# A change to a kernel

A Trainium2 kernel in raw Bass. Each change is traced through the code before it is run; then its result is given, and at the end why.

## The inputs

From the reference program:

~~~python
D_MODEL = 1024
BATCH = 1
SEQ = 1024
DEPTH = 2
N_A_LAYERS = DEPTH // 2
N_B_LAYERS = DEPTH - N_A_LAYERS
POOL_WINDOWS = (2, 4, 8, 16)
N_POOL_GROUPS = len(POOL_WINDOWS)
POOL_GROUP = D_MODEL // N_POOL_GROUPS
HEAD_DIM = 64
N_HEADS = D_MODEL // HEAD_DIM
N_KV_HEADS = 4
GQA_GROUP = N_HEADS // N_KV_HEADS
WINDOW = 128
BLOCK = 128
ROPE_THETA = 10000.0
D_FF = ((8 * D_MODEL + 3 * 256 - 1) // (3 * 256)) * 256
PLE_DIM = 256
RMS_EPS = 1e-6
NEG_INF = -1e30
kernel_name = "yoco_pool_swa_sink_hybrid"
_drawn_inputs = setup_inputs
def setup_inputs(seed: int = 0) -> dict:
    key = jax.random.key(seed)
    ks = jax.random.split(key, 20)
    f32 = jnp.float32
    def nrm(k, shape, fan_in):
        return jax.random.normal(k, shape, f32) * (fan_in ** -0.5)
    def gain(k, shape):
        return 1.0 + 0.05 * jax.random.normal(k, shape, f32)
    return {
        "x": jax.random.normal(ks[0], (BATCH, SEQ, D_MODEL), f32),
        "p": jax.random.normal(ks[1], (DEPTH, BATCH, SEQ, PLE_DIM), f32),
        "mix_pre_g": gain(ks[2], (DEPTH, D_MODEL)),
        "mix_post_g": gain(ks[3], (DEPTH, D_MODEL)),
        "ffn_pre_g": gain(ks[4], (DEPTH, D_MODEL)),
        "ffn_post_g": gain(ks[5], (DEPTH, D_MODEL)),
        "pool_w": nrm(ks[6], (N_A_LAYERS, N_POOL_GROUPS, POOL_GROUP, POOL_GROUP), POOL_GROUP),
        "pool_scale": 1.0 + 0.1 * jax.random.normal(ks[7], (N_A_LAYERS, D_MODEL), f32),
        "kv_norm_g": gain(ks[8], (D_MODEL,)),
        "w_k": nrm(ks[9], (D_MODEL, N_KV_HEADS * HEAD_DIM), D_MODEL),
        "w_v": nrm(ks[10], (D_MODEL, N_KV_HEADS * HEAD_DIM), D_MODEL),
        "w_q": nrm(ks[11], (N_B_LAYERS, D_MODEL, N_HEADS * HEAD_DIM), D_MODEL),
        "w_o": nrm(ks[12], (N_B_LAYERS, N_HEADS * HEAD_DIM, D_MODEL), N_HEADS * HEAD_DIM),
        "sinks": 0.5 * jax.random.normal(ks[13], (N_B_LAYERS, N_HEADS), f32),
        "w_ff_gate": nrm(ks[14], (DEPTH, D_MODEL, D_FF), D_MODEL),
        "w_ff_up": nrm(ks[15], (DEPTH, D_MODEL, D_FF), D_MODEL),
        "w_ff_down": nrm(ks[16], (DEPTH, D_FF, D_MODEL), D_FF),
        "ple_norm_g": gain(ks[17], (DEPTH, D_MODEL)),
        "w_ple_gate": nrm(ks[18], (DEPTH, D_MODEL, D_MODEL), D_MODEL),
        "w_ple_proj": nrm(ks[19], (DEPTH, PLE_DIM, D_MODEL), PLE_DIM),
    }
def setup_inputs(seed=0):
    import zlib
    import numpy as np
    out = dict(_drawn_inputs(seed))
    spreads = {}
    factors = {'sinks': 8.0, 'ple_norm_g': 6.444}
    for name, (base, spread) in spreads.items():
        noise = np.random.default_rng([zlib.crc32(name.encode()), seed]).standard_normal(out[name].shape)
        drawn = base * np.exp(spread * noise) if base else spread * noise
        out[name] = __import__('jax').numpy.asarray(drawn.astype(out[name].dtype))
    for name, factor in factors.items():
        out[name] = (out[name] * factor).astype(out[name].dtype)
    return out
~~~

## The kernel

This version passes the check below. Parts that the changes do not touch are left out, as marked.

~~~python
from contextlib import ExitStack
import numpy as np
import concourse.bass as bass
from concourse import mybir
P = 128
F32 = mybir.dt.float32
F32R = mybir.dt.float32r
BF16 = mybir.dt.bfloat16
ALU = mybir.AluOpType
ACT = mybir.ActivationFunctionType
AX = mybir.AxisListType
D = 1024
# ... lines 13 to 23 left out
D_FF = 2816
GROUP = 256
GROUPS = D_FF // GROUP
# ... lines 27 to 29 left out
SLOTS = 6
ORDER = ("A11", "S3", "S2", "A12", "S1", "A22", "S4")
ORDER_FIRST = ("A11", "A12", "S3", "S2", "S1", "A22", "S4")
def constants():
    s, t = np.arange(P)[:, None], np.arange(P)[None, :]
    first, inner, before = [], [], []
# ... lines 36 to 57 left out
def trunk(nc, I, out):
    ctx = ExitStack()
    with ctx:
# ... lines 61 to 63 left out
        def sem_c(name):
            s = sem(name)
            credited.append(s)
            return s
        families, rounds = {}, {}
        class Phase:
            def __init__(self, *events, count=PAIRS):
                self.base = {}
                for e in events:
                    if e not in families:
                        families[e], rounds[e] = [sem_c(f"{e}{p}") for p in range(2)], 0
# ... lines 75 to 107 left out
        Z = region("Z", 186 * KIB,
# ... lines 109 to 112 left out
                   at(24, ("a11_hi", FORM, F32R), ("a11_lo", FORM, F32R), ("a12_hi", FORM, F32R), ("a12_lo", FORM, F32R),
                      ("m7", [P, HALF], F32), ("d_s4_hi", [P, 2 * P], F32R), ("d_s4_lo", [P, 2 * P], F32R),
                      ("t1_hi", PIECES, F32R), ("t2_hi", PIECES, F32R), ("t3_hi", PIECES, F32R), ("t4_hi", PIECES, F32R),
                      ("wd_hi", [P, 7, HALF], F32R), ("wd_lo", [P, 7, HALF], F32R), ("d_ab_hi", [P, 4, 2 * P], F32R),
# ... lines 117 to 124 left out
                   at(82, ("wd_raw", [P, 7, HALF], F32)), at(158, ("s2_raw", FORM, F32)), at(162, ("a22_raw", FORM, F32)),
# ... lines 126 to 172 left out
        ps = ctx.enter_context(nc.psum_tensor("ps", [P, 8, HALF], F32))
# ... lines 174 to 197 left out
        def load_unit(sp, base, j, src, g=0):
            if not isinstance(g, int) or base + j + 6 * g >= SLOTS:
                sp.wait_ge(w_ready, base + j + 6 * g - SLOTS + 1)
            slot = raw[(base + j) % SLOTS]
            sp.dma_start(shape_of(src, slot), src).then_inc(loaded(base, j)[0], 16)
        def cut_hi(act, base, j, dst, g=0, columns=slice(0, D)):
# ... lines 204 to 206 left out
        def cut_lo(dve, base, j, dst_hi, dst_lo, g=0):
            dve.wait_ge(hi_done, base + j + 6 * g + 1)
            dve.tensor_tensor(dst_lo, shape_of(dst_lo, raw[(base + j) % SLOTS]), dst_hi.bitcast(F32),
                              ALU.subtract).then_inc(w_ready, 1)
# ... lines 211 to 237 left out
        def square_sum(act, s, i, p, ready=None):
            act.wait_ge(s["turned"][p], s.free("turned", i))
            if ready:
                ready(act, i, p)
# ... lines 242 to 264 left out
        def turned_lo(dve, s, i, p, hi, lo):
            dve.wait_ge(s["hi"][p], s.done("hi", i))
            dve.tensor_tensor(lo, banks(0).rearrange("p (k c) -> p k c", k=KD), hi.bitcast(F32),
                              ALU.subtract).then_inc(s["lo"][p], 1)
# ... lines 269 to 272 left out
        def staggered(eng, parts, before=(), after=(), head=True, tail=True, unrolled=False):
# ... lines 274 to 288 left out
            else:
                with eng.Fori(1, PAIRS - 1) as i:
# ... lines 291 to 304 left out
        def over_pairs(eng, body):
            body(0, False)
            with eng.Fori(1, PAIRS - 1) as i:
# ... lines 308 to 316 left out
        FN = {e: sem_c(f"ffn_norm_{e}") for e in ("ssum", "mean", "rstd", "xn", "turned", "hi", "lo", "raw")}
# ... lines 318 to 352 left out
        t_step = sem_c("ffn_form_step")
# ... lines 354 to 370 left out
        def fn_lo(dve, L, i, p):
            n = 2 * i + p
            dve.wait_ge(FN["hi"], done(TILES * L + n))
            if n < 4:
                for form, held in (("b11", 1), ("b21", 4)):
                    hi, lo = [piece(x, n) for x in xb[form]]
                    last = dve.tensor_tensor(lo, piece(t_raw[held], n), hi.bitcast(F32), ALU.subtract)
# ... lines 378 to 380 left out
        def fn_forms(dve, L, n):
# ... lines 382 to 384 left out
            dve.tensor_tensor(t1, ps[:, 6, :], t1, ALU.subtract).then_inc(t_step, 1)
            dve.tensor_tensor(t3, ps[:, 7, :], t3, ALU.subtract).then_inc(t_step, 1)
            dve.wait_ge(t_step, steps + 1)
            dve.tensor_tensor(t2, ps[:, 7, :], t1, ALU.subtract).then_inc(t_step, 1)
            dve.tensor_tensor(b22_lo, ps[:, 7, :], b22_hi.bitcast(F32), ALU.subtract).then_inc(FN["lo"], 1)
        def fn_fourth_form(dve, L, n):
# ... lines 391 to 393 left out
            dve.tensor_tensor(t4, t4, t2, ALU.subtract).then_inc(t_step, 1)
# ... lines 395 to 401 left out
        ple_added = [sem_c(f"ple{n}_added") for n in range(2)]
        post_added = [sem_c(f"ffn{n}_post_added") for n in range(2)]
        def row_load(eng, dst, src, s):
            eng.dma_start(dst[:, :], src.partition_broadcast(P)).then_inc(s, 16)
# ... lines 406 to 438 left out
        W = {n: (Z[f"{n.lower()}_hi"], Z[f"{n.lower()}_lo"]) for n in ORDER}
        X = {"A11": xb["b11"], "S3": xb["t3"], "S2": xb["t2"], "A12": xb["b21"], "S1": xb["t1"], "A22": xb["t4"],
             "S4": xb["b22"]}
        W_RAW = {n: Z[f"{n.lower()}_raw"] for n in ORDER + ("A21",)}
# ... lines 443 to 447 left out
        DA = {"A11": (ab_hi[:, 0, :], ab_lo[:, 0, :]), "A12": (ab_hi[:, 1, :], ab_lo[:, 1, :]),
              "S2": (ab_hi[:, 2, :], ab_lo[:, 2, :]), "A22": (ab_hi[:, 3, :], ab_lo[:, 3, :]),
              "S3": (ac_hi[:, 0, :], ac_lo[:, 0, :]), "S1": (ac_hi[:, 1, :], ac_lo[:, 1, :]),
              "S4": (s4_hi[:, :], s4_lo[:, :])}
        wd_hi, wd_lo, wd_raw = Z["wd_hi"], Z["wd_lo"], Z["wd_raw"]
        DB = {"A11": 0, "S3": 1, "A12": 2, "S4": 3, "S1": 4, "S2": 5, "A22": 6}
        DOWN = (("S3", 0, 7), ("A11", 0, 4), ("A11", 1, 3), ("S3", 1, 6), ("A12", 0, 4), ("S2", 0, 5), ("A12", 1, 3),
                ("S2", 1, 7), ("S1", 0, 5), ("A22", 0, 6), ("S1", 1, 7), ("S4", 0, 5), ("A22", 1, 3), ("S4", 1, 7))
        ADDS = (("S3", 0, 1, 0), ("S3", 0, 1, 1), ("S3", 1, 1, 0), ("S3", 1, 1, 1), ("A12", 0, 0, 0), ("A12", 1, 0, 0),
                ("S1", 0, 1, 1), ("A22", 0, 1, 0), ("S1", 1, 1, 1), ("S4", 0, 0, 1), ("A22", 1, 1, 0), ("S4", 1, 0, 1))
        F = {
            "product": sem_c("ffn_product_ready"), "copied": sem_c("ffn_bank_copied"),
            "form_loaded": {n: sem(f"ffn_loaded_{n.lower()}") for n in W_RAW},
            "form_sum": sem_c("ffn_form_summed"), "form_hi": sem_c("ffn_form_hi_done"), "form": sem_c("ffn_form_ready"),
            "wd_loaded": [sem(f"ffn_loaded_down{t}") for t in range(2)], "wd_sum": sem("ffn_down_form_summed"),
            "wd_hi": sem("ffn_down_hi_done"), "wd": sem("ffn_down_weights_ready"),
            "t_hi": sem("ffn_x_form_hi_done"), "t": sem("ffn_x_form_ready"),
            "silu": sem_c("ffn_silu_done"),
            "up0": sem_c("ffn_up0_done"), "up1": sem_c("ffn_up1_done"), "act": sem_c("ffn_act_done"),
            "d_sum": sem("ffn_act_form_summed"), "d_hi": sem("ffn_act_form_hi_done"), "d_form": sem("ffn_act_form_ready"),
            "down": sem("ffn_down_product_ready"), "d_copied": sem("ffn_down_bank_copied"), "summed": sem("ffn_down_summed"),
            "spilled": sem("ffn_spilled"), "back": [sem(f"ffn_back_loaded{j}") for j in range(TILES)],
# ... lines 470 to 473 left out
        SUMS = ("S3", "S1", "S2", "S4")
        def tau(L, g, t):
            return 2 * (GROUPS * L + g) + t
        def half_of(L, g, h):
            return 2 * (GROUPS * L + g) + h
        def is_first(g, t):
            return isinstance(g, int) and g == 0 and t == 0
        def is_last(g, t):
            return isinstance(g, int) and g == GROUPS - 1 and t == 1
        def following(g, t):
            return (g, 1) if t == 0 else (g + 1, 0)
        def preceding(g, t):
            return (g, 0) if t == 1 else (g - 1, 1)
        def nth(name, L, g, t):
            order = ORDER_FIRST if is_first(g, t) else ORDER
            return 1 + 7 * tau(L, g, t) + order.index(name) + 1
        def nth_sum(name, L, g, t):
            return 1 + 4 * tau(L, g, t) + SUMS.index(name) + 1
        def nth_copy(c, L, g, t):
            return 1 + 3 * tau(L, g, t) + c + 1
        def nth_down(name, j, u):
            return PRODUCTS * (u + 1) + [x[:2] for x in DOWN].index((name, j)) + 1
        def nth_add(k, u):
            return SUMMED * (u + 1) + k + 1
        def ffn_load(sp, name, source, L, g, t):
            w = I["w_ff_gate" if source[1] == "1" else "w_ff_up"][L].rearrange("(k p) n -> p k n", p=P)
            k = 4 * (int(source[2]) - 1)
            sp.dma_start(W_RAW[name][:, :, :], w[:, k:k + 4, bass.ds(g * GROUP + t * P, P)]
                         ).then_inc(F["form_loaded"][name], 16)
        def ffn_load_after(sp, name, source, L, g, t, freed_by):
            sp.wait_ge(F["product"], nth(name, L, *freed_by))
            ffn_load(sp, name, source, L, g, t)
        def ffn_load_down(sp, L, g):
            sp.wait_ge(F["down"], PRODUCTS * (half_of(L, g, 0) + 1))
            for t in range(2):
                sp.dma_start(wd_raw[:, 2 * t:2 * t + 2, :].rearrange("p c n -> p (c n)"),
                             I["w_ff_down"][L][bass.ds((2 * g + t) * P, P), :]).then_inc(F["wd_loaded"][t], 16)
        def ffn_load_tile(sp, L, g, t):
            if not is_first(g, t):
                ffn_load_after(sp, "S4", "a12", L, g, t, preceding(g, t))
            if not is_last(g, t):
                n = following(g, t)
                ffn_load_after(sp, "A11", "a11", L, *n, (g, t))
                sp.wait_ge(F["form_sum"], nth_sum("S4", L, g, t))
                ffn_load(sp, "A21", "a21", L, *n)
                for name, source in (("S3", "a11"), ("S2", "a22"), ("A12", "a12"), ("S1", "a22")):
                    ffn_load_after(sp, name, source, L, *n, (g, t))
            if t == 0 and not is_first(g, t):
                ffn_load_down(sp, L, g)
            if not is_last(g, t):
                ffn_load_after(sp, "A22", "a22", L, *n, (g, t))
        def ffn_product(pe, name, L, g, t):
            bank = {"A11": 0, "A12": 0, "S2": 1, "S1": 1, "S4": 1, "A22": 2, "S3": 3}[name]
            fresh = name in ("A11", "S3")
            pe.wait_ge(F["form"], nth(name, L, g, t))
            for k in range(4):
                w, x = [y[:, k, :] for y in W[name]], [y[:, :, k, :] for y in X[name]]
                pe.matmul(ps[:, bank, :], w[0], x[0], start=fresh and k == 0, stop=False, skip_group_check=not fresh)
                pe.matmul(ps[:, bank, :], w[0], x[1], start=False, stop=False, skip_group_check=not fresh)
                last = pe.matmul(ps[:, bank, :], w[1], x[0], start=False, stop=k == 3, skip_group_check=not fresh)
            last.then_inc(F["product"], 1)
        def ffn_pe_prime(pe, *primed):
            for bank in primed:
                pe.matmul(ps[:, bank, :], W["A11"][0][:, 0, :], X["A11"][0][:, :, 0, :], start=True, stop=True)
        def ffn_pe_first(pe, L):
            g, t = 0, 0
            fn_turn(pe, L, PAIRS - 1, 0)
            pe.wait_ge(F["form"], nth("A11", L, g, t))
            ffn_pe_prime(pe, 1, 2)
            ffn_product(pe, "A11", L, g, t)
            pe.wait_ge(F["copied"], nth_copy(0, L, g, t))
            ffn_product(pe, "A12", L, g, t)
            fn_turn(pe, L, PAIRS - 1, 1)
            pe.wait_ge(F["t"], 4 * L + 1)
            ffn_product(pe, "S3", L, g, t)
            pe.wait_ge(F["t"], 4 * L + 2)
            ffn_product(pe, "S2", L, g, t)
            pe.wait_ge(F["t"], 4 * L + 3)
            pe.wait_ge(F["copied"], nth_copy(2, L, g, t))
            ffn_product(pe, "S1", L, g, t)
            pe.wait_ge(F["t"], 4 * L + 4)
            ffn_product(pe, "A22", L, g, t)
            pe.wait_ge(F["up1"], 1 + tau(L, g, t) + 1)
            ffn_product(pe, "S4", L, g, t)
            ffn_pe_prime(pe, 5)
        def ffn_pe_tile(pe, L, g, t):
            n = tau(L, g, t)
            pe.wait_ge(F["silu"], 1 + 2 * n - 1)
            ffn_product(pe, "A11", L, g, t)
            pe.wait_ge(F["copied"], nth_copy(1, L, *preceding(g, t)))
            if t == 1:
                pe.wait_ge(F["summed"], SUMMED * (half_of(L, g, 0) + 1))
            ffn_product(pe, "S3", L, g, t)
            if t == 0:
                ffn_pe_down(pe, L, g - 1, 0, (g, t))
            pe.wait_ge(F["copied"], nth_copy(0, L, g, t))
            ffn_product(pe, "S2", L, g, t)
            ffn_product(pe, "A12", L, g, t)
            pe.wait_ge(F["copied"], nth_copy(2, L, g, t))
            ffn_product(pe, "S1", L, g, t)
            if t == 0:
                ffn_pe_down(pe, L, g - 1, 1, (g, t))
            ffn_product(pe, "A22", L, g, t)
            pe.wait_ge(F["up1"], 1 + n + 1)
            ffn_product(pe, "S4", L, g, t)
        def ffn_pe_down(pe, L, g, h, beside, during=None):
            u = half_of(L, g, h)
            for name, j, bank in DOWN:
                if (name, j) == ("S3", 0):
                    pe.wait_ge(F["wd"], 4 * (GROUPS * L + g + 1))
                    pe.wait_ge(F["summed"], SUMMED * (u + 1))
                    pe.wait_ge(F["d_form"], 4 * u + 1)
                if (name, j) == ("A11", 0):
                    pe.wait_ge(F["d_form"], 4 * u + 2)
                if (name, j) == ("A11", 1):
                    pe.wait_ge(F["copied"], nth_copy(1, L, *beside))
                if (name, j) == ("S2", 0):
                    pe.wait_ge(F["d_form"], 4 * u + 3)
                if (name, j) == ("S4", 0):
                    pe.wait_ge(F["d_form"], 4 * u + 4)
                if (name, j) in D_COPIED:
                    pe.wait_ge(F["d_copied"], 4 * u + 1 + D_COPIED.index((name, j)))
                if (name, j) == ("S4", 0):
                    pe.wait_ge(F["summed"], nth_add(6, u))
                if (name, j) == ("S4", 1):
                    pe.wait_ge(F["summed"], nth_add(8, u))
                fresh = name in ("A11", "S3")
                rows_, b = slice(j * P, (j + 1) * P), DB[name]
                a = [x[:, rows_] for x in DA[name]]
                pe.matmul(ps[:, bank, :], a[0], wd_hi[:, b, :], start=fresh, stop=False, skip_group_check=not fresh)
                pe.matmul(ps[:, bank, :], a[0], wd_lo[:, b, :], start=False, stop=False, skip_group_check=not fresh)
                pe.matmul(ps[:, bank, :], a[1], wd_hi[:, b, :], start=False, stop=True, skip_group_check=not fresh
                          ).then_inc(F["down"], 1)
                if during:
                    during(name, j)
        D_COPIED = (("A12", 0), ("A12", 1), ("S1", 0), ("S1", 1))
        def d_copy_first(act, L, g, h, j):
            u = half_of(L, g, h)
            act.wait_ge(F["down"], nth_down("A11", j, u))
            if j == 1:
                act.wait_ge(F["summed"], nth_add(1, u))
            act.activation(ps[:, (5, 7)[j], :], ps[:, (4, 3)[j], :], ACT.Copy).then_inc(F["d_copied"], 1)
        def d_copy_u(act, L, g, h, j):
            u = half_of(L, g, h)
            act.wait_ge(F["down"], nth_down("S2", j, u))
            act.wait_ge(F["summed"], nth_add((3, 5)[j], u))
# ... lines 620 to 622 left out
        def d_his(act, L, g, h):
# ... lines 624 to 629 left out
            if h == 0:
                act.activation(ab_hi[:, 2:4, :], ab_raw[:, 2:4, :], ACT.Copy).then_inc(F["d_hi"], 1)
            else:
                act.activation(ab_hi[:, 2, :], ab_raw[:, 2, :], ACT.Copy)
                act.activation(ab_hi[:, 3, :], act_late[:, 1, QUARTER:], ACT.Copy).then_inc(F["d_hi"], 1)
            act.wait_ge(F["d_sum"], 4 * u + 4)
            act.activation(s4_hi[:, :], s4_raw[:, :], ACT.Copy).then_inc(F["d_hi"], 1)
        def form_hi(act, name, L, g, t):
            if name in SUMS:
                act.wait_ge(F["form_sum"], nth_sum(name, L, g, t))
            else:
                act.wait_ge(F["form_loaded"][name], 16 * (tau(L, g, t) + 1))
            act.activation(W[name][0][:, :, :], form_raw(name), ACT.Copy).then_inc(F["form_hi"], 1)
        def form_raw(name):
            return W_RAW["A21" if name == "S2" else name][:, :, :]
        def wd_his(act, L, g, batches):
            r = GROUPS * L + g
            for b in batches:
                act.wait_ge(F["wd_sum"], 4 * r + (2, 2, 3, 4)[b])
                slots = slice(2 * b, min(2 * b + 2, 7))
                act.activation(wd_hi[:, slots, :], wd_raw[:, slots, :], ACT.Copy).then_inc(F["wd_hi"], 1)
        def gate_silu(act, L, g, t, h):
            n, r = tau(L, g, t), GROUPS * L + g
            act.wait_ge(F["product"], nth(("A12", "S4")[h], L, g, t))
            if h == 0:
                act.wait_ge(F["down"], nth_down(*(("S2", 1), ("A22", 1))[t], 2 * r - 1))
# ... lines 656 to 659 left out
        def copy_first(act, L, g, t):
            act.wait_ge(F["product"], nth("A11", L, g, t))
            act.wait_ge(F["silu"], 1 + 2 * tau(L, g, t))
            act.activation(ps[:, 1, :], ps[:, 0, :], ACT.Copy).then_inc(F["copied"], 1)
        def copy_m7(act, L, g, t):
            act.wait_ge(F["product"], nth("S3", L, g, t))
            act.wait_ge(F["act"], 1 + 2 * tau(L, g, t))
            act.activation(m7[:, :], ps[:, 3, :], ACT.Copy).then_inc(F["copied"], 1)
        def copy_u(act, L, g, t):
            act.wait_ge(F["product"], nth("S2", L, g, t))
            act.wait_ge(F["up0"], 1 + tau(L, g, t))
            act.activation(ps[:, 2, :], ps[:, 1, :], ACT.Copy).then_inc(F["copied"], 1)
        def ffn_act_first(act, L):
# ... lines 673 to 677 left out
            form_hi(act, "S3", L, g, t)
# ... lines 679 to 685 left out
            form_hi(act, "S2", L, g, t)
            t_hi(1)
            form_hi(act, "S1", L, g, t)
            form_hi(act, "A22", L, g, t)
# ... lines 690 to 692 left out
            form_hi(act, "S4", L, g, t)
            copy_m7(act, L, g, t)
            copy_u(act, L, g, t)
            n = following(g, t)
            for name in ("A11", "S3", "S2", "A12", "S1"):
                form_hi(act, name, L, *n)
        def ffn_act_tile(act, L, g):
            t, p, n, down = 0, preceding(g, 0), following(g, 0), g - 1
            gate_silu(act, L, *p, 1)
            form_hi(act, "S2", L, g, t)
            d_his(act, L, down, 0)
            copy_first(act, L, g, t)
            copy_m7(act, L, g, t)
            form_hi(act, "A12", L, g, t)
            for j in range(2):
                d_copy_first(act, L, down, 0, j)
            form_hi(act, "S1", L, g, t)
            for j in range(2):
                d_copy_u(act, L, down, 0, j)
            form_hi(act, "A22", L, g, t)
            form_hi(act, "S4", L, g, t)
            copy_u(act, L, g, t)
            d_his(act, L, down, 1)
            form_hi(act, "A11", L, *n)
            for j in range(2):
                d_copy_first(act, L, down, 1, j)
            form_hi(act, "S3", L, *n)
            for j in range(2):
                d_copy_u(act, L, down, 1, j)
            gate_silu(act, L, g, t, 0)
            for name in ("S2", "A12", "S1"):
                form_hi(act, name, L, *n)
# ... lines 725 to 795 stand in the diff
            dve.wait_ge(F["copied"], nth_copy(1, L, g, t))
            if is_first(g, t):
                dve.wait_ge(FN["xn"], done(TILES * L + TILES - 1))
            if not isinstance(g, int) or g > 0:
                dve.wait_ge(F["d_form"], 4 * half_of(L, g, 0))
            dve.tensor_tensor(act_late[:, t, :], ps[:, 1, :], m7[:, :], ALU.add).then_inc(F["up1"], 1)
        def up_first_half(dve, L, g, t):
            dve.wait_ge(F["product"], nth("A22", L, g, t))
            dve.wait_ge(F["copied"], nth_copy(1, L, g, t))
            dve.tensor_tensor(m7[:, :], ps[:, 2, :], m7[:, :], ALU.add).then_inc(F["up0"], 1)
        def times_up(dve, L, g, t, h):
            n = tau(L, g, t)
# ... lines 808 to 815 left out
        def d_sums(dve, L, g, h):
# ... lines 817 to 822 left out
            dve.wait_ge(F["act"], 1 + 2 * tau(L, g, 1) + h + 1)
            dve.wait_ge(F["down"], PRODUCTS * (u + 1))
            dve.tensor_tensor(s3, a11, a21, ALU.subtract).then_inc(F["d_sum"], 1)
            dve.tensor_tensor(s1, a21, a22, ALU.add).then_inc(F["d_sum"], 1)
            dve.wait_ge(F["d_sum"], 4 * u + 2)
            dve.tensor_tensor(s2, a22, s3, ALU.subtract).then_inc(F["d_sum"], 1)
            dve.wait_ge(F["d_sum"], 4 * u + 3)
            dve.tensor_tensor(s4_raw[:, :], a12, s2, ALU.subtract).then_inc(F["d_sum"], 1)
        def d_los(dve, L, g, h):
            u = half_of(L, g, h)
            dve.wait_ge(F["d_sum"], 4 * u + 4)
            dve.wait_ge(F["d_hi"], 4 * u + 1)
            dve.tensor_tensor(ac_lo[:, :, :], ac_raw[:, :, :], ac_hi[:, :, :].bitcast(F32), ALU.subtract
                              ).then_inc(F["d_form"], 1)
            dve.wait_ge(F["d_hi"], 4 * u + 2)
            a1 = ab_raw[:, 0:2, :] if h == 0 else act_late[:, :, 0:QUARTER]
            dve.tensor_tensor(ab_lo[:, 0:2, :], a1, ab_hi[:, 0:2, :].bitcast(F32), ALU.subtract).then_inc(F["d_form"], 1)
            dve.wait_ge(F["d_hi"], 4 * u + 3)
            if h == 0:
                dve.tensor_tensor(ab_lo[:, 2:4, :], ab_raw[:, 2:4, :], ab_hi[:, 2:4, :].bitcast(F32), ALU.subtract
                                  ).then_inc(F["d_form"], 1)
            else:
                dve.tensor_tensor(ab_lo[:, 2, :], ab_raw[:, 2, :], ab_hi[:, 2, :].bitcast(F32), ALU.subtract)
                dve.tensor_tensor(ab_lo[:, 3, :], act_late[:, 1, QUARTER:], ab_hi[:, 3, :].bitcast(F32), ALU.subtract
                                  ).then_inc(F["d_form"], 1)
            dve.wait_ge(F["d_hi"], 4 * u + 4)
            dve.tensor_tensor(s4_lo[:, :], s4_raw[:, :], s4_hi[:, :].bitcast(F32), ALU.subtract).then_inc(F["d_form"], 1)
        def d_adds(dve, L, g, h, first_group=False, between=None):
            u, bank_of, begun = half_of(L, g, h), {x[:2]: x[2] for x in DOWN}, set()
            for k, (name, j, q, c) in enumerate(ADDS):
                dve.wait_ge(F["down"], nth_down(name, j, u))
                n = 4 * h + 2 * q + j
                dst, src = H[:, n * D + c * HALF:n * D + (c + 1) * HALF], ps[:, bank_of[name, j], :]
                if first_group and (n, c) not in begun:
                    begun.add((n, c))
                    dve.tensor_copy(dst, src).then_inc(F["summed"], 1)
                else:
                    dve.tensor_tensor(dst, dst, src, ALU.add).then_inc(F["summed"], 1)
                if between:
                    between(k)
        def ffn_dve_first(dve, L):
            g, t = 0, 0
            def t_lo(m, k):
                dve.wait_ge(F["t_hi"], 4 * L + k)
                dve.wait_ge(t_step, 1 + 16 * (L + 1))
                dve.tensor_tensor(xb[f"t{m}"][1][:, :, :, :], t_raw[m][:, :, :, :], xb[f"t{m}"][0][:, :, :, :].bitcast(F32),
                                  ALU.subtract).then_inc(F["t"], 1)
# ... lines 870 to 874 left out
            form_lo(dve, "S3", L, g, t)
            t_lo(3, 1)
            t_lo(2, 2)
            form_lo(dve, "S2", L, g, t)
            t_lo(1, 3)
            form_lo(dve, "S1", L, g, t)
# ... lines 881 to 927 stand in the diff
            if n0 + j >= 1:
                act.wait_ge(f["mean2"], n0 + j)
            if j == 3:
                act.wait_ge(F["down"], PRODUCTS * (half_of(L, GROUPS, 0) + 1))
            junk = Z["ffn_junk" if j < 3 else "late_junk"]
            act.activation(junk[:, :], H[:, j * D:(j + 1) * D], ACT.Square, scale=D ** -0.5,
# ... lines 934 to 961 left out
        G = {
            "gate": [sem_c(f"ple_gate_ready{c}") for c in range(2)],
            "proj": sem_c("ple_proj_ready0"),
            "sig": [sem_c(f"ple_sigmoid_done{c}") for c in range(2)],
            "prod": [sem_c(f"ple_gated{c}") for c in range(2)],
# ... lines 967 to 1031 left out
        def p_lo(dve, L, i, p):
            s = S[f"ple{L}"]
            dve.wait_ge(s["p_hi"][p], s.done("p_hi", i))
            dve.tensor_tensor(pT[p][1][:, :, :], p_raw[p][:, :, :], pT[p][0][:, :, :].bitcast(F32),
                              ALU.subtract).then_inc(s["p_lo"][p], 1)
# ... lines 1037 to 1039 left out
        k_copied = [sem_c(f"kv_k_copied{p}") for p in range(2)]
# ... lines 1041 to 1066 left out
        def rope(dve, base, src1, src2, c, s, dst1, dst2, ta, tb, bank_read, n=1):
# ... lines 1068 to 1070 left out
            dve.tensor_tensor(dst1[0], dst1[1](ta), dst1[1](tb), ALU.subtract).then_inc(rope_step, 1)
# ... lines 1072 to 1094 left out
        q_out = [sem_c(f"q_out_ready{c}") for c in range(2)]
        q_rot = [sem_c(f"q_rotated{c}") for c in range(2)]
        q_turned, q_copied = sem_c("q_turned"), sem_c("q_copied")
# ... lines 1098 to 1153 left out
        def scores(pe, n):
# ... lines 1155 to 1159 left out
            for m in range(GQA):
                half = slice(HEAD * (m % 2), HEAD * (m % 2 + 1))
# ... lines 1162 to 1165 left out
        def softmax_max(dve, n):
            t, g, par = n // 4, n % 4, n % 2
            gs = slice(GQA * g, GQA * (g + 1))
# ... lines 1169 to 1177 left out
        def softmax_exp(act, n):
            g, par = n % 4, n % 2
            gs = slice(GQA * g, GQA * (g + 1))
# ... lines 1181 to 1184 left out
            for m in range(GQA):
                sl = slice(m * 256, (m + 1) * 256)
# ... lines 1187 to 1189 left out
        def softmax_recip(dve, n):
            gs = slice(GQA * (n % 4), GQA * (n % 4 + 1))
# ... lines 1192 to 1195 left out
        def softmax_norm(pool, n):
            g = n % 4
            gs = slice(GQA * g, GQA * (g + 1))
# ... lines 1199 to 1250 left out
        def o_lo(dve, i, p):
            dve.wait_ge(s_o["hi"][p], s_o.done("hi", i))
            dve.tensor_tensor(xt_lo[p][:, :, :].rearrange("p k c -> p (k c)"),
                              qo[:, bass.ds(2 * i + p, 1), :].rearrange("p a b -> p (a b)"),
                              xt_hi[p][:, :, :].rearrange("p k c -> p (k c)").bitcast(F32), ALU.subtract
# ... lines 1256 to 1260 left out
        def o_first_lo(pool):
            pool.wait_ge(s_o["hi"][0], s_o.done("hi", 0))
            pool.tensor_tensor(o_first[1][:, :, :].rearrange("p k c -> p (k c)"), qo[:, 0, :],
                               o_first[0][:, :, :].rearrange("p k c -> p (k c)").bitcast(F32), ALU.subtract
# ... lines 1265 to 1289 left out
        def _(sp):
# ... lines 1291 to 1306 left out
            def ffn_loads(L):
                s = S[("pool", "o")[L]]
                def spill_tile(j):
                    sp.wait_ge(s["added"][j % 2], s.done("added", j // 2))
                    sp.dma_start(spill[L][:, j * D:(j + 1) * D], H[:, j * D:(j + 1) * D]).then_inc(F["spilled"], 16)
                first = (0, 0)
                if L == 1:
                    sp.wait_ge(s["used"][0], s.done("used", 0))
                ffn_load(sp, "A11", "a11", L, *first)
                ffn_load(sp, "A12", "a12", L, *first)
                if L == 1:
                    sp.wait_ge(F["form_sum"], nth_sum("S4", 0, GROUPS - 1, 1))
                ffn_load(sp, "A21", "a21", L, *first)
                for j in range(5):
                    spill_tile(j)
                if L == 1:
                    sp.wait_ge(s["lo"][0], s.done("lo", PAIRS - 1))
                ffn_load(sp, "S2", "a22", L, *first)
                spill_tile(5)
                spill_tile(6)
                for p in range(2):
                    sp.wait_ge(s["used"][p], s.done("used", PAIRS - 1))
                ffn_load(sp, "S3", "a11", L, *first)
                ffn_load(sp, "S1", "a22", L, *first)
                sp.wait_ge(FN["ssum"], done(TILES * L + TILES - 1))
                ffn_load(sp, "A22", "a22", L, *first)
                spill_tile(TILES - 1)
                ffn_load(sp, "S4", "a12", L, *first)
# ... lines 1335 to 1337 left out
                with sp.Fori(1, GROUPS - 1) as g:
                    for t in range(2):
                        ffn_load_tile(sp, L, g, t)
                for t in range(2):
                    ffn_load_tile(sp, L, GROUPS - 1, t)
            def ple_loads(L):
                base, last = BASE[f"ple{L}"], (GROUPS - 1, 1)
                def load_back(j):
                    sp.dma_start(Z[f"back{j}"][:, :], spill[L][:, j * D:(j + 1) * D]).then_inc(F["back"][j], 16)
                for k in range(SLOTS):
                    sp.wait_ge(F["product"], nth("A11" if (base + k) % SLOTS < 4 else "S3", L, *last))
                    load_unit(sp, base, k, rows(I["w_ple_gate"][L], k))
                sp.wait_ge(F["spilled"], 16 * TILES * (L + 1))
                for name, tiles in (("S2", (4, 5)), ("S1", (0, 1)), ("A22", (2, 3, 6, 7))):
                    sp.wait_ge(F["product"], nth(name, L, *last))
# ... lines 1353 to 1356 left out
                sp.wait_ge(F["down"], PRODUCTS * (half_of(L, GROUPS, 0) + 1))
# ... lines 1358 to 1385 left out
        def _(pool):
            for s in credited:
                pool.sem_inc(s, 1)
            pool.sem_inc(F["down"], PRODUCTS)
            pool.sem_inc(F["summed"], SUMMED)
# ... lines 1391 to 1399 left out
            def ffn(L):
# ... lines 1401 to 1403 left out
                with pool.Fori(1, GROUPS - 1) as g:
                    ffn_pool(pool, L, g)
                ffn_pool(pool, L, GROUPS - 1)
# ... lines 1407 to 1433 left out
        def _(act):
# ... lines 1435 to 1438 left out
            def first_forms(L):
                return at_last(lambda i, p: [form_hi(act, n, L, 0, 0) for n in ("A11", "A12")])
# ... lines 1441 to 1454 left out
            def ffn(L):
                s_ple = S[f"ple{L}"]
                last = GROUPS - 1
# ... lines 1458 to 1481 left out
                act.wait_ge(F["d_form"], 4 * half_of(L, GROUPS, 0))
# ... lines 1483 to 1497 left out
                act.wait_ge(F["down"], PRODUCTS * (half_of(L, GROUPS, 0) + 1))
# ... lines 1499 to 1501 left out
            def ple(L):
                name = f"ple{L}"
                s = S[name]
                def ready(act, i, p):
                    act.wait_ge(post_added[L], 1 + 2 * i + p + 1)
# ... lines 1507 to 1510 left out
                staggered(act, [(1, lambda i, p: slot_hi(act, s, i, p)), (1, lambda i, p: p_hi(act, L, i, p)),
                                (2, lambda i, p: square_sum(act, s, i, p, ready)),
# ... lines 1513 to 1521 left out
            def ready(act, i, p):
                act.wait_ge(ple_added[0], 3 + 2 * (2 * i + p))
            def q_cut(i, p):
                if isinstance(i, int) and i == 0 and p == 0:
                    cut_hi(act, BASE["mask"], 0, mask[:, 0, :], columns=slice(0, 2 * P))
# ... lines 1527 to 1529 left out
            kv_parts = [(1, lambda i, p: slot_hi(act, s_kv, i, p)), (2, next_gain("kv", I["kv_norm_g"], S["ple0"])),
                        (2, lambda i, p: square_sum(act, s_kv, i, p, ready)),
                        (0, q_cut), (-1, lambda i, p: kv_act(act, i, p))]
            q_parts = [(1, lambda i, p: slot_hi(act, s_q, i, p)), (2, next_gain("q", I["mix_pre_g"][1], s_kv)),
                       (2, lambda i, p: square_sum(act, s_q, i, p, ready)), (0, at_last(lambda i, p: softmax_exp(act, 0))),
# ... lines 1535 to 1574 left out
        def _(dve):
            def first_forms(L):
                return at_last(lambda i, p: [form_lo(dve, n, L, 0, 0) for n in ("A11", "A12")])
# ... lines 1578 to 1592 left out
            def pool_cut_lo(i, p):
                for j in range(2):
                    hi, lo = [w[:, 4 * j:4 * j + 4, :] for w in w_pool]
                    dve.wait_ge(pool_w_hi, j + 1)
                    dve.tensor_tensor(lo, shape_of(lo, pool_raw[j]), hi.bitcast(F32), ALU.subtract).then_inc(pool_w_ready, 1)
# ... lines 1598 to 1605 left out
            def ffn(L):
                s_before, s_ple = S[("pool", "o")[L]], S[f"ple{L}"]
                add_post(dve, s_before, PAIRS - 1, 1)
                last = GROUPS - 1
# ... lines 1610 to 1631 left out
                d_los(dve, L, last, 0)
                d_adds(dve, L, last, 0)
                d_sums(dve, L, last, 1)
                d_los(dve, L, last, 1)
# ... lines 1636 to 1719 left out
        def _(pe):
# ... lines 1721 to 1734 left out
            def ffn(L):
# ... lines 1736 to 1744 left out
                pe.wait_ge(F["summed"], SUMMED * (half_of(L, GROUPS, 0) + 1))
# ... lines 1746 to 1788 left out
    I = {}
    for name, a in arrays.items():
        I[name] = nc.dram_tensor(f"in_{name}", a.shape, _mybir.dt.from_np(a.dtype), kind="ExternalInput").ap()
# ... lines 1792 to 1795 left out
~~~

## The check

Each version is built for the chip and then run in the instruction-level simulator with its race detector on. The run must end, and the outputs must be finite and agree with the reference within bounds. A version can fail by a data race, a semaphore race, a deadlock, NaN or inf, wrong values, a read of memory that it has not written, or a refusal by the build. The simulator fills memory that was never written with NaN and refuses most reads of bytes that still belong to an earlier tile.

## Change 1, to the kernel above

~~~diff
--- before.py
+++ after.py
@@ -725,71 +725,73 @@
         def ffn_act_second(act, L, g):
             t, p, n = 1, (g, 0), following(g, 1)
             gate_silu(act, L, *p, 1)
+            wd_his(act, L, g, (0, 1))
             copy_first(act, L, g, t)
             form_hi(act, "A22", L, g, t)
+            wd_his(act, L, g, (2, 3))
+            copy_m7(act, L, g, t)
             form_hi(act, "S4", L, g, t)
-            copy_m7(act, L, g, t)
-            wd_his(act, L, g, (0, 1))
             copy_u(act, L, g, t)
-            wd_his(act, L, g, (2, 3))
             if not is_last(g, t):
                 form_hi(act, "A11", L, *n)
             gate_silu(act, L, g, t, 0)
             if not is_last(g, t):
                 form_hi(act, "S3", L, *n)
-        def form_sum(pool, name, L, g, t):
+        def form_sum(eng, name, L, g, t):
             other, op = {"S3": ("A21", ALU.subtract), "S1": ("A21", ALU.add), "S2": ("S3", ALU.subtract),
                          "S4": ("S2", ALU.subtract)}[name]
-            pool.wait_ge(F["form_loaded"][name], 16 * (tau(L, g, t) + 1))
+            eng.wait_ge(F["form_loaded"][name], 16 * (tau(L, g, t) + 1))
             if name == "S4":
-                pool.wait_ge(F["form"], nth("S2", L, g, t))
+                eng.wait_ge(F["form"], nth("S2", L, g, t))
             if other == "A21":
-                pool.wait_ge(F["form_loaded"]["A21"], 16 * (tau(L, g, t) + 1))
+                eng.wait_ge(F["form_loaded"]["A21"], 16 * (tau(L, g, t) + 1))
             else:
-                pool.wait_ge(F["form_sum"], nth_sum("S1" if name == "S2" else other, L, g, t))
-            pool.tensor_tensor(form_raw(name), W_RAW[name][:, :, :], form_raw(other) if other != "A21" else
+                eng.wait_ge(F["form_sum"], nth_sum("S1" if name == "S2" else other, L, g, t))
+            eng.tensor_tensor(form_raw(name), W_RAW[name][:, :, :], form_raw(other) if other != "A21" else
                                W_RAW["A21"][:, :, :], op).then_inc(F["form_sum"], 1)
-        def wd_sums(pool, L, g):
-            r = GROUPS * L + g
-            slot = [wd_raw[:, k, :] for k in range(7)]
-            pool.wait_ge(F["wd_loaded"][0], 16 * (r + 1))
-            pool.tensor_tensor(slot[4], slot[1], slot[0], ALU.subtract).then_inc(F["wd_sum"], 1)
-            pool.wait_ge(F["wd_loaded"][1], 16 * (r + 1))
-            pool.wait_ge(F["wd_sum"], 4 * r + 1)
-            pool.tensor_tensor(slot[1], slot[3], slot[1], ALU.subtract).then_inc(F["wd_sum"], 1)
-            pool.tensor_tensor(slot[5], slot[3], slot[4], ALU.subtract).then_inc(F["wd_sum"], 1)
-            pool.wait_ge(F["wd_sum"], 4 * r + 3)
-            pool.tensor_tensor(slot[6], slot[2], slot[5], ALU.subtract).then_inc(F["wd_sum"], 1)
-        def wd_los(pool, L, g):
-            r = GROUPS * L + g
-            pool.wait_ge(F["wd_sum"], 4 * r + 4)
-            for b in range(4):
-                slots = slice(2 * b, min(2 * b + 2, 7))
-                pool.wait_ge(F["wd_hi"], 4 * r + b + 1)
-                pool.tensor_tensor(wd_lo[:, slots, :], wd_raw[:, slots, :], wd_hi[:, slots, :].bitcast(F32), ALU.subtract
-                                   ).then_inc(F["wd"], 1)
         def ffn_pool_first(pool, L):
             for name in SUMS:
                 form_sum(pool, name, L, 0, 0)
         def ffn_pool(pool, L, g):
-            n1, n2 = (g, 1), (g + 1, 0)
+            n = (g, 1)
             if not is_first(g, 0):
                 form_sum(pool, "S4", L, g, 0)
-            for name in ("S3", "S1", "S2"):
-                form_sum(pool, name, L, *n1)
-            wd_sums(pool, L, g)
-            form_sum(pool, "S4", L, *n1)
-            if not is_last(*n1):
-                form_sum(pool, "S3", L, *n2)
-            wd_los(pool, L, g)
-            if not is_last(*n1):
-                for name in ("S1", "S2"):
-                    form_sum(pool, name, L, *n2)
-        def form_lo(dve, name, L, g, t):
-            dve.wait_ge(F["form_hi"], nth(name, L, g, t))
+                for name in ("A12", "S1"):
+                    form_lo(pool, name, L, g, 0)
+            form_sum(pool, "S3", L, *n)
+            if not is_first(g, 0):
+                for name in ("A22", "S4"):
+                    form_lo(pool, name, L, g, 0)
+            form_lo(pool, "A11", L, *n)
+            form_sum(pool, "S1", L, *n)
+            form_sum(pool, "S2", L, *n)
+            for name in ("S3", "S2"):
+                form_lo(pool, name, L, *n)
+        def wd_sums(dve, L, g):
+            r = GROUPS * L + g
+            slot = [wd_raw[:, k, :] for k in range(7)]
+            dve.wait_ge(F["wd_loaded"][0], 16 * (r + 1))
+            dve.tensor_tensor(slot[4], slot[1], slot[0], ALU.subtract).then_inc(F["wd_sum"], 1)
+            dve.wait_ge(F["wd_loaded"][1], 16 * (r + 1))
+            dve.wait_ge(F["wd_sum"], 4 * r + 1)
+            dve.tensor_tensor(slot[1], slot[3], slot[1], ALU.subtract).then_inc(F["wd_sum"], 1)
+            dve.tensor_tensor(slot[5], slot[3], slot[4], ALU.subtract).then_inc(F["wd_sum"], 1)
+            dve.wait_ge(F["wd_sum"], 4 * r + 3)
+            dve.tensor_tensor(slot[6], slot[2], slot[5], ALU.subtract).then_inc(F["wd_sum"], 1)
+        def wd_los(dve, L, g, batches):
+            r = GROUPS * L + g
+            for b in batches:
+                slots = slice(2 * b, min(2 * b + 2, 7))
+                dve.wait_ge(F["wd_hi"], 4 * r + b + 1)
+                if b == 0:
+                    dve.wait_ge(F["wd_sum"], 4 * r + 4)
+                dve.tensor_tensor(wd_lo[:, slots, :], wd_raw[:, slots, :], wd_hi[:, slots, :].bitcast(F32), ALU.subtract
+                                  ).then_inc(F["wd"], 1)
+        def form_lo(eng, name, L, g, t):
+            eng.wait_ge(F["form_hi"], nth(name, L, g, t))
             if name == "S3":
-                dve.wait_ge(F["form_sum"], nth_sum("S2", L, g, t))
-            dve.tensor_tensor(W[name][1][:, :, :], form_raw(name), W[name][0][:, :, :].bitcast(F32),
+                eng.wait_ge(F["form_sum"], nth_sum("S2", L, g, t))
+            eng.tensor_tensor(W[name][1][:, :, :], form_raw(name), W[name][0][:, :, :].bitcast(F32),
                               ALU.subtract).then_inc(F["form"], 1)
         def up_second_half(dve, L, g, t):
             dve.wait_ge(F["product"], nth("S1", L, g, t))
@@ -881,47 +883,50 @@
             form_lo(dve, "A22", L, g, t)
             t_lo(4, 4)
             form_lo(dve, "S4", L, g, t)
-            n = following(g, t)
-            form_lo(dve, "A11", L, *n)
             up_second_half(dve, L, g, t)
-            form_lo(dve, "S3", L, *n)
             up_first_half(dve, L, g, t)
             times_up(dve, L, g, t, 0)
-            form_lo(dve, "S2", L, *n)
+            n = following(g, t)
+            dve.wait_ge(F["form"], nth("S2", L, *n))
+            for name in ("A12", "S1"):
+                form_lo(dve, name, L, *n)
         def ffn_dve_tile(dve, L, g, first_group=False):
             t, p, n, down = 0, preceding(g, 0), following(g, 0), g - 1
             times_up(dve, L, *p, 1)
+            d_los(dve, L, down, 0)
             form_lo(dve, "S2", L, g, t)
-            d_los(dve, L, down, 0)
             if first_group:
                 dve.wait_ge(F["spilled"], 16 * TILES * (L + 1))
             d_adds(dve, L, down, 0, first_group)
-            form_lo(dve, "A12", L, g, t)
             d_sums(dve, L, down, 1)
-            form_lo(dve, "S1", L, g, t)
             d_los(dve, L, down, 1)
-            form_lo(dve, "A22", L, g, t)
-            form_lo(dve, "S4", L, g, t)
             d_adds(dve, L, down, 1, first_group)
             up_second_half(dve, L, g, t)
-            form_lo(dve, "A11", L, *n)
-            form_lo(dve, "S3", L, *n)
+            dve.wait_ge(F["form"], nth("S2", L, *n))
+            for name in ("A12", "S1"):
+                form_lo(dve, name, L, *n)
             up_first_half(dve, L, g, t)
             times_up(dve, L, g, t, 0)
-            form_lo(dve, "S2", L, *n)
         def ffn_dve_second(dve, L, g):
             t, p, n = 1, (g, 0), following(g, 1)
+            wd_sums(dve, L, g)
             times_up(dve, L, *p, 1)
-            for name in ("A12", "S1", "A22", "S4"):
-                form_lo(dve, name, L, g, t)
+            form_lo(dve, "A22", L, g, t)
+            wd_los(dve, L, g, (0, 1))
+            form_sum(dve, "S4", L, g, t)
+            wd_los(dve, L, g, (2, 3))
+            form_lo(dve, "S4", L, g, t)
             if not is_last(g, t):
                 form_lo(dve, "A11", L, *n)
+                form_sum(dve, "S3", L, *n)
             up_second_half(dve, L, g, t)
             up_first_half(dve, L, g, t)
             times_up(dve, L, g, t, 0)
+            if not is_last(g, t):
+                form_sum(dve, "S1", L, *n)
+                form_sum(dve, "S2", L, *n)
+                form_lo(dve, "S3", L, *n)
             d_sums(dve, L, g, 0)
-            if not is_last(g, t):
-                form_lo(dve, "S3", L, *n)
         def ffn_post_act(act, L, j):
             f, n0 = F, TILES * L
             act.wait_ge(f["summed"], nth_add((9, 11, 7, 10)[j % 4], half_of(L, GROUPS - 1, j // 4)))
~~~

### Trace

1. Hunks in order.
- `ffn_act_second`: `wd_his` batches 0,1 move before `copy_first`, and 2,3 go between `form_hi` A22 and `copy_m7`. S4's cut comes after `copy_m7`. Touches `wd_sum`, `wd_hi`, `form_hi`, `copied`.
- `form_sum`: the engine becomes a parameter. Touches `form_sum` and the raw weight forms.
- `ffn_pool`: now also runs `form_lo` for A12, S1, A22, S4 of (g,0) and A11, S3, S2 of (g,1). Touches `form` and the `*_lo` forms.
- `wd_sums` and `wd_los`: go to the vector queue, the latter in batches.
- `form_lo`: the engine becomes a parameter.
- `ffn_dve_first`: loses A11, S3, S2 of (0,1). It waits on `form` and then does A12, S1.
- `ffn_dve_tile`: keeps S2 of (g,0), then waits on `form` and does A12, S1 of (g,1).
- `ffn_dve_second`: gains the `wd` work and the sums S4 of (g,1) and S3, S1, S2 of (g+1,0).

2. Operand legality on Pool. The new Pool work is `eng.tensor_tensor(W[name][1]..., form_raw(name), W[name][0]...)`. All three operands are regions of Z in SBUF and no PSUM is touched. Pool already ran `wd_los` with the same operand kinds. Legal.

3. Count of `form_sum`, now raised by two engines. For (g,1), Pool raises S3, S1, S2 and vector raises S4. Vector's S4 waits on `nth_sum("S2")`, so it follows Pool's three. Vector then raises S3, S1, S2 of (g+1,0). Pool's S4 of (g+1,0) waits on their third and on `form` at S2. Pool's S3 of (g+1,1) follows its own S4. At the layer change, Pool's first sum needs A21, and that load waits on `nth_sum("S4", 0, GROUPS - 1, 1)`. One order only.

4. Count of `form` in the steady state, g=1, L=0.
- tau is 2, so A11..S4 of (1,0) are 16..22 and those of (1,1) are 23..29.
- Vector raises 16 and 17 in `ffn_dve_second` of g=0, and 18 (S2) in `ffn_dve_tile`.
- Pool's `form_sum` S4 waits on 18. Pool then raises 19..22 and 23, 24, 25.
- Vector waits `nth("S2", L, *n)` = 25 and raises 26, 27, then 28, 29 and the following 30.
- Each handover has a wait. A middle trip and the last have the same shape, the last without the following tile.

5. The same count at the first tile. (0,0) is raised wholly by vector: A11 is 2, A12 3, S3 4, S2 5, S1 6, A22 7, S4 8. Pool's first increment is A11 of (0,1), meant to be 9. `is_first(0, 0)` skips the branch with `form_sum` S4, so this entry has no wait on `form`. Does anything else hold Pool until vector has raised 8?

6. What Pool does wait for:
- `form_sum` S3 of (0,1) needs the loads of S3 and A21. By `ffn_load_tile` these need products A11 and S3 of (0,0), and sum S4. Product S3 needs `form` 4.
- `form_lo` A11 needs `form_hi` at 9. On ACT, `form_hi` A11 of (0,1) follows `form_hi` S4, `copy_m7` and `copy_u`. `copy_u` needs product S2, hence `form` 5. Its `up0` wait is at 1, which the credit already meets. `copy_m7` waits `act` at 1, also credited.
- Nothing printed needs `form` 6, 7 or 8. Vector still has `form_lo` S1, A22, `t_lo(4, 4)` and `form_lo` S4 to do. Those wait for ACT, but ACT does not wait for them. ACT lines 690 to 692 and Pool lines 1401 to 1403 are left out; they are not guessed at.

7. Consequence. The product for S4 does `pe.wait_ge(F["form"], nth(name, L, g, t))` with 8. If Pool's A11 increment comes before vector's S4 increment, the value 8 is met with `s4_lo` not yet written. In the earlier code all increments of `form` after the credit came from one in-order vector queue. Here two engines raise it with no order between increments 8 and 9, so a wait can be met by different increments. Layer 1 repeats this with its own base.

8. Removed order beside it. `ffn_pe_first` ends with `ffn_pe_prime(pe, 5)`, which reads `W["A11"][0]`, that is `a11_hi`. ACT rewrites `a11_hi` in `form_hi` A11 of (0,1). Earlier, vector's `form_lo(dve, "A11", L, *n)` stood before `up_second_half`, so PE's wait on `up1` at 2 put the prime after that rewrite. Now `up_second_half` waits only for product S1, `copied` 3 and the norm. `copied` 4, which S1 needs, comes from `copy_u`, before `form_hi` A11 on ACT. So the write of `a11_hi` and the prime's read have no certain order. This is a second fault, a data race on SBUF, and it lies one product after the wait of step 7. An early Pool increment could also carry that order by accident, since Pool had waited for the rewrite.

9. The `wd` work.
- `wd_his` 0,1 wait `wd_sum` 4r+2; slots 0..3 are final by then, since the third sum writes slot 5 and the fourth slot 6.
- Batch 2 waits 4r+3 and batch 3 waits 4r+4.
- `wd_los` batch 0 waits 4r+4, and `wd_hi` is raised by ACT alone.
- The PE wait `4 * (GROUPS * L + g + 1)` still gets four increments per group.

10. Cycles.
- In `ffn_dve_tile` the wait on `form` at S2 of (g,1) needs ACT's cut of S2, which follows `gate_silu` of (g,0,0). Its printed waits need PE products and down products, all before S4. PE's S4 needs `up1`, which vector has already raised.
- In `ffn_dve_second`, `form_lo` S4 needs `copy_m7`, which needs `act` from `times_up(dve, L, *p, 1)`, earlier on vector.
- Sum S4 of (g,1) needs its load after product S4 of (g,0), and nothing there waits on vector again.
- No cycle appears. Four lines of `gate_silu` are left out.

11. Weighing. Two orders are lost at the first tile. The `form` count is raised by Pool and vector without order, and PE's wait for S4 meets it first. The read of `a11_hi` by the prime comes after that wait. The forecast is a semaphore race on `ffn_form_ready`, with the data race on `a11_hi` as the near alternative.

Verdict before the run: it fails with a semaphore race (chance of passing: 7 in 100).

### Result

The version failed with a semaphore race.

~~~text
SemaphoreRace: Pool (I-896) increments semaphore 191:ffn_form_ready from 8 to 9 and is not ordered after PE (I-7442)'s wait for it >= 6, which can be met by DVE (I-3885) (incremented it to 6) and also by this update: on hardware the wait may pass after either.
~~~

## Trying a fix

Steps 5 to 7 found it: Pool's 8 to 9 is A11 of (0,1). PE's wait for 6 is product S1's, likewise unordered. Pool must first wait for vector's 8 (S4). Step 8's `a11_hi` race is mended too: PE's last prime must follow ACT's rewrite.

~~~diff
--- before.py
+++ after.py
@@ -556,4 +556,5 @@
             pe.wait_ge(F["up1"], 1 + tau(L, g, t) + 1)
             ffn_product(pe, "S4", L, g, t)
+            pe.wait_ge(F["form_hi"], nth("A11", L, *following(g, t)))
             ffn_pe_prime(pe, 5)
         def ffn_pe_tile(pe, L, g, t):
@@ -763,4 +764,6 @@
                 for name in ("A22", "S4"):
                     form_lo(pool, name, L, g, 0)
+            if is_first(g, 0):
+                pool.wait_ge(F["form"], nth("S4", L, g, 0))
             form_lo(pool, "A11", L, *n)
             form_sum(pool, "S1", L, *n)
~~~

Pool's increment to 9 now follows all of vector's through 8, which PE's waits for 6, 7 and 8 count. PE's wait for `form_hi` at 9 puts the prime after the new `a11_hi`, and the next rewrite needs a later A11 product. Neither wait needs a later PE or Pool step, so no cycle appears. The counts are unchanged. What remains is an order once carried by vector's moved cuts in left-out lines. Chance of passing: 77 in 100.

The patched version passed the check.

The pass confirms that Pool's wait closes the reported race; the wait before the prime was never tested alone, and nothing was run on a chip. Both cure their faults. "Must first wait" and "must follow" are too strong: separate semaphores, or a prime before the A11 product (if no left-out line uses bank 5 in between) or on another form, could also give safe orders. In the first tile of each layer, Pool's A11, S3 and S2 remainders no longer overlap vector's S1, A22 and S4.

## Why change 1 failed

By the race detector's rule, where each increment adds 1, as here, an increment that a wait did not count must be ordered after that wait, or after the increments that the wait counted. Pool's first increment had neither order; before the change vector's in-order queue gave the second. A chip would be exposed too: the engines are independent processors, so a lagging vector queue could give PE an unfinished remainder (not run).

The trace in hindsight. Steps 5 to 7 decided it: the first tile skips the handover, and products S3 and S2 need only `form` 4 and 5. Steps 5 and 6 passed over the wait on `form` at 5 in the S4 sum of `ffn_pool_first`, likely called in left-out lines before Pool's A11; it does not order Pool after 6, 7 or 8. Step 11 is false in "PE's wait for S4 meets it first": the S1 product's wait comes earlier. Step 7's case at 8 cannot occur: PE's `up1` wait before the S4 product already puts it after vector's `form_lo` S4. Step 6 left ACT lines 690 to 692 and Pool lines 1401 to 1403 open; the message settles that they give no order. Step 8's second fault, the prime reading `a11_hi`, was not reported. The printed waits of the failing version give it no order. Step 10's absence of a cycle rested partly on left-out `gate_silu` lines; the patched version ran to its end.

To carry over. When work that increments a counting semaphore is split between two engines, check every handover for an order, such as a wait, and the first tile separately where a skipped branch carries it, and find the lowest pending wait that the early increment could meet.
